# A change to a kernel

A Trainium2 kernel in raw Bass. Each change is traced through the code before it is run; then its result is given, and at the end why.

## The inputs

From the reference program:

~~~python
D_MODEL = 1024
BATCH = 1
SEQ = 256
DEPTH = 1
GRID_W = 64
HEAD_DIM = 64
NA_HEADS = 8
NA_KH_MAX = 8
NA_KW = 16
NA_WIDTH = NA_HEADS * HEAD_DIM
SWA_Q_HEADS = 8
SWA_KV_HEADS = 2
SWA_WINDOW = 128
SWA_BLOCK = 128
SWA_Q_WIDTH = SWA_Q_HEADS * HEAD_DIM
SWA_KV_WIDTH = SWA_KV_HEADS * HEAD_DIM
ROPE_THETA = 500000.0
ROPE_DIM = HEAD_DIM // 4
D_FF = 4 * D_MODEL
IN_WIDTH = 3 * NA_WIDTH + SWA_Q_WIDTH + 2 * SWA_KV_WIDTH + 2 * D_MODEL
IN_SPLITS = [
    NA_WIDTH,
    2 * NA_WIDTH,
    3 * NA_WIDTH,
    3 * NA_WIDTH + SWA_Q_WIDTH,
    3 * NA_WIDTH + SWA_Q_WIDTH + SWA_KV_WIDTH,
    3 * NA_WIDTH + SWA_Q_WIDTH + 2 * SWA_KV_WIDTH,
    3 * NA_WIDTH + SWA_Q_WIDTH + 2 * SWA_KV_WIDTH + D_MODEL,
]
DEEPNORM_ALPHA = (2.0 * DEPTH) ** 0.25
DEEPNORM_BETA = (8.0 * DEPTH) ** -0.25
LN_EPS = 1e-5
MASK_VALUE = -1e30
DEPTH_2 = 2
N_A = DEPTH_2 // 2
N_B = DEPTH_2 - N_A
POOL_WINDOWS = (2, 4, 8, 16)
N_POOL_GROUPS = len(POOL_WINDOWS)
N_KV_HEADS = 4
WINDOW = 128
def setup_inputs(seed=0):
    out = dict(first_inputs(seed))
    for name, value in second_inputs(seed + 1).items():
        if name != "x":
            out[name + "_2"] = value
    return out
def setup_inputs(seed=0):
    import zlib
    import numpy as np
    out = dict(_drawn_inputs(seed))
    spreads = {}
    factors = {'b_in': 6.442,
     'na_rpb': 8.0,
     'swa_sink': 8.0,
     'w_branch_swa': 2.695,
     'b_ff1': 3.956,
     'sinks_2': 3.289,
     'ffn_conv_b_2': 3.724}
    for name, (base, spread) in spreads.items():
        noise = np.random.default_rng([zlib.crc32(name.encode()), seed]).standard_normal(out[name].shape)
        drawn = base * np.exp(spread * noise) if base else spread * noise
        out[name] = __import__('jax').numpy.asarray(drawn.astype(out[name].dtype))
    for name, factor in factors.items():
        out[name] = (out[name] * factor).astype(out[name].dtype)
    return out
~~~

## The kernel

This version passes the check below. Parts that the changes do not touch are left out, as marked.

~~~python
from contextlib import ExitStack
import numpy as np
import concourse.bass as bass
from concourse import mybir
F32 = mybir.dt.float32
F32R = mybir.dt.float32r
BF16 = mybir.dt.bfloat16
I32 = mybir.dt.int32
ALU = mybir.AluOpType
ACT = mybir.ActivationFunctionType
AX_X = mybir.AxisListType.X
P = 128
T = 256
TT = T // P
D = 1024
DC = D // P
HD = 64
# ... lines 18 to 25 left out
ALPHA = float(2.0 ** 0.25)
# ... lines 27 to 33 left out
UNIT = 2048
UC = UNIT // DC
WIDE = UNIT // 2
RING = 3
U_QKV = 0
U_GATE = U_QKV + 9
U_BRANCH = U_GATE + 8
U_WOUT = U_BRANCH + 4
U_FF = U_WOUT + 4
PAIRS1 = F1 // (2 * P)
U_POOL = U_FF + 2 * PAIRS1
U_GLU0 = U_POOL + 1
PAIRS2 = F2 // (2 * P)
U_KV = U_GLU0 + 3 * PAIRS2
U_Q = U_KV + 2
U_WO = U_Q + 4
U_GLU1 = U_WO + 4
N_UNITS = U_GLU1 + 3 * PAIRS2
SWAPS = {U_BRANCH + 1: U_BRANCH + 2, U_BRANCH + 2: U_BRANCH + 1, U_FF + 2 * PAIRS1 - 4: U_FF + 2 * PAIRS1 - 3, U_FF + 2 * PAIRS1 - 3: U_FF + 2 * PAIRS1 - 4}
# ... lines 53 to 59 stand in the diff
    if j == PAIRS2 - 1:
        return base + 3 * j - 2, base + 3 * j - 1
    return (base + 3 * j - 1, base + 3 * j) if j else (base, base + 1)
def glu_kind(n):
    for base in (U_GLU0, U_GLU1):
        for j in range(PAIRS2):
            if n in glu_ups(base, j):
                return base, glu_ups(base, j).index(n)
    return n % RING
JOINT_PAIRS = PAIRS2 - 2
# ... lines 70 to 72 left out
def output_tile_units():
    units = list(range(U_QKV, U_BRANCH))
    units += [U_FF] + [U_FF + 1 + 2 * j for j in range(PAIRS1 - 2)] + [U_FF + 2 * PAIRS1 - 4]
    for base in (U_GLU0, U_GLU1):
# ... lines 77 to 79 left out
UP_INDEX = {n: q for q, n in enumerate(output_tile_units())}
# ... lines 81 to 85 left out
def reads_before(n):
    if n in FF_JOINT_UNITS:
        return UP_INDEX[n]
    if n in FF_LAST_UNITS:
        return UP_INDEX[FF_LAST_UNITS[0]]
    return max([UP_INDEX[m] + 1 for m in UP_INDEX if m < n and glu_kind(m) == glu_kind(n)], default=0)
GATES_PAUSE = (1, 8)
OUT_MOST = 2
LN1, LN2, MIXPRE0, MIXPOST0, FFNPRE0, FFNPOST0, MIXPRE1, MIXPOST1, FFNPRE1, FFNPOST1 = range(10)
S_LN0 = 10
POST = (MIXPOST0, FFNPOST0, MIXPOST1, FFNPOST1)
PRE = (FFNPRE0, MIXPRE1, FFNPRE1)
BOTH = TT
ROOTS = [(LN1, 0), (LN1, 1), (LN2, 0), (MIXPRE0, 0), (LN2, 1), (MIXPRE0, 1), (MIXPOST0, 0), (MIXPOST0, 1),
# ... lines 100 to 102 left out
ROOT = {root: i for i, root in enumerate(ROOTS)}
# ... lines 104 to 108 left out
X_LN0, X_O1, X_MIXED, X_LN1, X_POOL, X_FFN0, X_KV, X_Q, X_O2, X_FFN1 = range(10)
# ... lines 110 to 135 left out
        self.eng, self.sem, self.n, self.offset = eng, sem, 0, 0
# ... lines 137 to 145 left out
class Straight:
# ... lines 147 to 150 left out
    def up(self, q):
# ... lines 152 to 154 left out
class Looped:
# ... lines 156 to 161 left out
    def up(self, q):
# ... lines 163 to 165 left out
STRAIGHT = Straight()
GLU_ROUNDS = (PAIRS2 - 5) // 2
def build(nc, x, w_stream, params, consts, bands, rpb, positions, out):
    ctx = ExitStack()
    with ctx:
        def sb(name, shape, dt=F32):
            return ctx.enter_context(nc.sbuf_tensor(name, shape, dt))
        def sem(name):
            return ctx.enter_context(nc.semaphore(name))
# ... lines 175 to 178 left out
        x_hi = [x_both[s][:, :, 0, :] for s in range(2)]
        x_lo = [x_both[s][:, :, 1, :] for s in range(2)]
# ... lines 181 to 185 left out
        ident = sb("ident", [P, P])
# ... lines 187 to 193 left out
        cos2 = sb("cos2", [P, T])
        sin2 = sb("sin2", [P, T])
        res = sb("res", [P, TT, D])
        proj = sb("proj", [P, 18, T])
# ... lines 198 to 205 left out
        stat = sb("stat", [P, 11, 8])
# ... lines 207 to 232 left out
        band = proj[:, DC + 2:16, :].rearrange("p c n -> p (c n)")[:, 0:len(POOL_WINDOWS) * BAND_W]
        x_tok = gates[:, 0:8, :].rearrange("p (t c) n -> p t (c n)", t=TT)
        xn_tok = gates[:, 8:16, :].rearrange("p (t c) n -> p t (c n)", t=TT)
        pos_i = probs[0][:, 0:T].bitcast(I32)
        tmp_rot = [gates[:, 12:14, :], gates[:, 14:16, :]]
        angle = [scores[0][:, 0:T], scores[0][:, T:2 * T], scores[1][:, 0:T], scores[1][:, T:2 * T]]
        v_tok2 = v_tok[:, :, 0:4 * HD]
# ... lines 240 to 246 stand in the diff
        slot_free = {U_WO + 2: U_WO, U_GLU1 + 1: U_WO}
        def hi_of(n):
            return far_hi[n] if n in far_hi else w_hi[n % RING][:, :]
        def lo_of(n):
            return far_lo[n] if n in far_lo else w_lo[n % RING][:, :]
        def wide(w, c):
            return w.rearrange("p (h c n) -> p h c n", h=2, c=4)[:, :, c % 4, :]
        diff = [*up, aux]
        wout_bank = [[down[0], down[1]], [up[2], up[0]]]
        def row_bank(k):
            return aux if k == MIXPRE1 else down[0]
# ... lines 258 to 271 left out
        w_lo_ready = sem("w_lo_ready")
        unit_done = sem("unit_done")
        up_read = sem("up_read")
        x_hi_ready = sem("x_hi_ready")
        x_ready = sem("x_ready")
# ... lines 277 to 299 left out
        x_turned = sem("x_turned")
# ... lines 301 to 308 left out
        x_new = sem("x_new")
        pre_squared = sem("pre_squared")
        var_ready = sem("var_ready")
        rstd_ready = sem("rstd_ready")
# ... lines 313 to 316 left out
        rot_read = sem("rot_read")
        rot_ready = sem("rot_ready")
        v_turned = sem("v_turned")
        v_ready = sem("v_ready")
# ... lines 321 to 329 left out
        mixed_ready = sem("mixed_ready")
        mask_ready = sem("mask_ready")
        sink_added = sem("sink_added")
        sink_ready = sem("sink_ready")
        wo_done = sem("wo_done")
        down_done = sem("down_done")
# ... lines 336 to 341 stand in the diff
        mid_f32 = sem("mid_f32")
        mid_hi_ready = sem("mid_hi_ready")
        mid_ready = sem("mid_ready")
        diff_done = sem("diff_done")
        out_stored = sem("out_stored")
        block = ctx.enter_context(nc.Block())
        def pcol(name, c, n=1):
            return par[:, PAR[name] + c:PAR[name] + c + n]
# ... lines 350 to 355 left out
        def pair_view(ap):
            return ap.rearrange("p (t n) -> p t n", t=2)
        def twice(ap):
            return ap.unsqueeze(1).to_broadcast([P, 2, T])
        hi_count, at_ = {}, 0
        for f in range(10):
            hi_count[f] = at_
            at_ += 4 if f == X_MIXED else DC
        def hi_ready(fill, c):
            return hi_count[fill] + (c // 2 if fill == X_MIXED else c) + 1
        def tok(buf, t, q):
            return buf[:, t, q * HALF:(q + 1) * HALF]
        def row_half(buf, which, q):
            return buf[:, which, q * HALF:(q + 1) * HALF]
        def sums_of(k):
# ... lines 371 to 376 stand in the diff
        def _(sp):
            for t in range(TT):
                sp.dma_start(x_tok[:, t, :], x[t * P:(t + 1) * P, :]).then_inc(x_landed[t], 16)
            for n in range(RING):
                sp.dma_start(w32[n][:, :], w_stream[n]).then_inc(w_landed[n], 16)
# ... lines 382 to 387 left out
            def load_unit(n):
                sp.wait_ge(w_lo_ready, n - RING + 1)
                for first in (U_WOUT, U_WO):
# ... lines 391 to 407 left out
            for swapped, first_after in STREAM_BREAKS:
                rounds = (swapped - first) // RING
                with sp.Fori(0, rounds) as i:
                    for k in range(RING):
                        s = (first + k) % RING
                        sp.wait_ge(w_lo_ready, first - RING + k + 1 + RING * i)
# ... lines 414 to 419 left out
            for t in range(TT):
                for q in range(2):
                    sp.wait_ge(x_new, 4 * POST.index(FFNPOST1) + 2 * t + q + 1)
                    sp.dma_start(out[t * P:(t + 1) * P, q * HALF:(q + 1) * HALF], tok(res, t, q)).then_inc(out_stored, 16)
            sp.wait_ge(out_stored, 16 * 2 * TT)
        @block.gpsimd
        def _(pool):
# ... lines 427 to 430 left out
            g.memset(ident[:, :], 0.0).then_inc(ident_zero, 1)
# ... lines 432 to 441 left out
            for i, name in enumerate(name for pair in VECTOR_PAIRS for name in pair):
                scale = ALPHA if name in ("ln0_g", "ln0_b", "ln1_g", "ln1_b") else 1.0
# ... lines 444 to 460 left out
            def inverse_root(k, t):
                pool.wait_ge(var_ready, ROOT[k, t] + 1)
                a, n = (0, TT) if t == BOTH else (t, 1)
                g.tensor_tensor(stat[:, k, 2 + a:2 + a + n], stat[:, k, a:a + n], neg_half[:, 0:n], ALU.pow)\
                    .then_inc(rstd_ready, 1)
# ... lines 466 to 514 left out
        def _(act):
# ... lines 516 to 530 left out
            for c in range(DC):
                if c % 2 == 0:
                    act.wait_ge(ln0_turned, c // 2 + 1)
                a.activation(x_hi[X_LN0 % 2][:, c, :], turned_chunk(c), ACT.Identity, bias=pcol("ln0_b", c),
                             scale=pcol("ln0_g", c)).then_inc(x_hi_ready, 1)
# ... lines 536 to 608 left out
            for gr in range(4):
# ... lines 610 to 612 left out
                a.activation(x_hi[X_MIXED % 2][:, 2 * gr:2 * gr + 2, :], raw[:, 2 * gr:2 * gr + 2, :], ACT.Copy,
                             scale=0.5).then_inc(x_hi_ready, 1)
# ... lines 615 to 620 left out
            for c in range(DC):
                if c % 2 == 0:
                    act.wait_ge(x_turned, 4 * TURN_LN1 + c // 2 + 1)
                a.activation(x_hi[X_LN1 % 2][:, c, :], turned_chunk(c), ACT.Identity, bias=pcol("ln1_b", c),
                             scale=pcol("ln1_g", c)).then_inc(x_hi_ready, 1)
# ... lines 626 to 637 left out
            def joint_relu_square(at, n, j):
                act.wait_ge(unit_done, at.unit(n + 1))
                low, tmp = glu_halves(0)[1], pair_view(probs[0][:, :])
# ... lines 641 to 674 left out
            def mean_square(k, t, u, src, done):
                if k in POST:
                    dump = proj[:, 10 + 2 * t + u, :].bitcast(BF16)
                else:
                    dump = pre_junk[2 * t + u]
                a.activation(dump, src, ACT.Square, scale=1.0 / 32.0, accum_out=sums_of(k)[:, t, u:u + 1])\
                    .then_inc(done, 1)
            for t in range(TT):
# ... lines 683 to 685 left out
                if t == 0:
# ... lines 687 to 689 left out
                    a.activation(part, part, ACT.Copy, scale=stat[:, MIXPRE0, 2:3]).then_inc(band_scaled, 1)
            load_rows(row_b, 4, row_b_landed)
            next_split(STRAIGHT, U_FF + 2 * PAIRS1 - 1)
            for c in range(DC):
                if c % 2 == 0:
                    act.wait_ge(diff_done, c // 2 + 1)
                a.activation(x_hi[X_POOL % 2][:, c, :], diff[c // 2][:, (c % 2) * T:(c % 2 + 1) * T], ACT.Copy,
                             scale=pcol("mix_pre0", c)).then_inc(x_hi_ready, 1)
            for t in range(TT):
                for q in range(2):
                    if 2 * t + q < 3:
                        act.wait_ge(pool_done, 2 * t + q + 1)
                    else:
                        act.wait_ge(unit_done, U_POOL + 1)
                    mean_square(MIXPOST0, t, q, down[2 * t + q][:, :], sq_ready)
            next_split(STRAIGHT, U_POOL)
            def fill(k_post, k_pre, fills):
                b = POST.index(k_post)
                for q in range(2):
                    act.wait_ge(x_new, 4 * b + q + 1)
                    mean_square(k_pre, 0, q, tok(res, 0, q), pre_squared)
                name, which = fills[0]
                for c in range(DC):
                    if c % 2 == 0:
                        act.wait_ge(x_turned, 4 * TURN[k_post] + c // 2 + 1)
                    a.activation(x_hi[which % 2][:, c, :], turned_chunk(c), ACT.Copy, scale=pcol(name, c))\
                        .then_inc(x_hi_ready, 1)
                for q in range(2):
                    act.wait_ge(x_new, 4 * b + 2 + q + 1)
                    mean_square(k_pre, 1, q, tok(res, 1, q), pre_squared)
                for name, which in fills[1:]:
                    for c in range(DC):
                        if c % 2 == 0:
                            act.wait_ge(x_ready, DC * fills[0][1] + c + 2)
                        a.activation(x_hi[which % 2][:, c, :], turned_chunk(c), ACT.Copy, scale=pcol(name, c))\
                            .then_inc(x_hi_ready, 1)
            def post_squares(base, n_last, k):
                for t in range(TT):
                    if t:
                        next_split(STRAIGHT, n_last - 1)
                    for q in range(2):
                        if 2 * t + q < 3:
                            act.wait_ge(down_done, DOWN_BASE[base] + 2 * t + q + 1)
                        else:
                            act.wait_ge(unit_done, n_last + 1)
                        mean_square(k, t, q, down[2 * t + q][:, :], sq_ready)
            def glu_pair(at, base, layer, j):
# ... lines 737 to 742 left out
                for kind in range(2):
                    if joint(j):
                        act.wait_ge(unit_done, at.unit(units[kind] + 1))
                        a.activation(pair_view(probs[kind][:, :]), glu_halves(kind)[1], ACT.Copy).then_inc(low_copied, 1)
# ... lines 747 to 750 left out
                    act.wait_ge(up_read, at.up(UP_INDEX[units[kind]] + 1))
# ... lines 752 to 767 left out
                a.activation(mid_hi[2 if ends else j % 2][:, :, :], glu_m, ACT.Copy).then_inc(mid_hi_ready, 1)
                if ends:
                    next_split(at, units[1] + 1)
            def glu(base, layer):
# ... lines 772 to 776 left out
                    at = Looped(i, 4, 2)
                    glu_pair(at, base, layer, 3)
                    glu_pair(at, base, layer, 4)
                for j in range(3 + 2 * GLU_ROUNDS, PAIRS2):
                    glu_pair(STRAIGHT, base, layer, j)
            fill(MIXPOST0, FFNPRE0, [("ffn_pre0", X_FFN0)])
# ... lines 783 to 789 stand in the diff
                return pcol("sink2", h)
            def projected(n, tiles):
                act.wait_ge(unit_done, n + 1)
                a.activation(proj[:, tiles:tiles + 2, :], pair_view(up[n % RING][:, :]), ACT.Copy).then_inc(up_read, 1)
            def exps2(h):
                g = 16 + h
                act.wait_ge(negmax_ready, g + 1)
                act.wait_ge(pt_done, g - 2)
                for t, (lo, hi) in enumerate(spans2):
                    ins = a.activation(probs[g % 3][:, lo:hi], down[h % 2][:, lo:hi], ACT.Exp,
                                       bias=small[:, 0, 2 * g + t:2 * g + t + 1], scale=SCALE,
                                       accum_out=small[:, 1, 2 * g + t:2 * g + t + 1])
                ins.then_inc(p_ready, 1)
            def sinks2(p):
# ... lines 804 to 813 stand in the diff
            projected(U_Q + 1, 6)
            exps2(0)
            exps2(1)
            sinks2(0)
            next_split(STRAIGHT, U_Q + 1)
            for p in range(8):
# ... lines 820 to 825 left out
                if p < 2:
                    projected(U_Q + 2 + p, 8 + 2 * p)
# ... lines 828 to 830 left out
            for t in range(TT):
                for q in range(2):
                    act.wait_ge(*((wo_done, q + 1) if t == 0 else (unit_done, U_WO + q + 3)))
# ... lines 834 to 839 left out
        def _(pe):
# ... lines 841 to 845 left out
            def token_product(out_ap, xh, xl, w, slot, first, last):
                m(out_ap, xl, w_hi[slot][:, w], start=first, stop=False, skip_group_check=True)
                m(out_ap, xh, w_hi[slot][:, w], start=False, stop=False, skip_group_check=True)
                return m(out_ap, xh, w_lo[slot][:, w], start=False, stop=last, skip_group_check=True)
            def wide_product(out_ap, xh, xl, hi, lo, c):
                m(out_ap, xl, wide(hi, c), start=(c == 0), stop=False, skip_group_check=True)
                m(out_ap, xh, wide(hi, c), start=False, stop=False, skip_group_check=True)
                return m(out_ap, xh, wide(lo, c), start=False, stop=(c == DC - 1), skip_group_check=True)
            def tile(at, n, t, fill, chunks_from=None):
                s = n % RING
                if t == 0:
                    pe.wait_ge(w_lo_ready, at.unit(n + 1))
                    if reads_before(n):
                        pe.wait_ge(up_read, at.up(reads_before(n)))
                for c in range(DC):
                    if chunks_from is not None and t == 0:
                        pe.wait_ge(x_ready, chunks_from + c + 1)
                    ins = product(up[s][:, t * T:(t + 1) * T], c * UC + t * P, s, x_hi[fill % 2][:, c, :],
# ... lines 864 to 870 stand in the diff
                    pe.wait_ge(up_read, reads_before(n))
                def term(w, x, c, first, last):
                    for t in range(2):
                        ins = m(up[s][:, t * T:(t + 1) * T], w[:, c * UC + t * P:c * UC + (t + 1) * P], x[:, c, :],
                                start=(first and c == 0 and t == 0), stop=(last and c == DC - 1), skip_group_check=True)
                    return ins
                for c in range(DC):
                    if c % 2 == 0 or fill != X_MIXED:
                        pe.wait_ge(x_hi_ready, hi_ready(fill, c))
                    term(hi_of(n), x_hi[fill % 2], c, True, False)
                    if low == "with":
                        term(lo_of(n), x_hi[fill % 2], c, False, False)
                if low == "second":
                    pe.wait_ge(w_lo_ready, n + 1)
                    for c in range(DC):
                        term(lo_of(n), x_hi[fill % 2], c, False, False)
# ... lines 887 to 892 stand in the diff
                        ins = term(lo_of(n), x_hi[fill % 2], c, False, True)
                ins.then_inc(unit_done, 1)
            def joint_tile(bank, s, t, fill):
                for c in range(0, DC, 2):
                    cols = [slice(k * UC + t * P, k * UC + (t + 1) * P) for k in (c, c + 1)]
                    for k, w in zip((c, c + 1), cols):
                        m(bank, w_hi[s][:, w], x_both[fill % 2][:, k, :, :], start=(k == 0), stop=False,
                          skip_group_check=True)
                    for k, w in zip((c, c + 1), cols):
                        ins = m(bank[:, T:2 * T], w_lo[s][:, w], x_hi[fill % 2][:, k, :], start=False,
                                stop=(k == DC - 1), skip_group_check=True)
                return ins
            def glu_tile(at, n, t, fill, kind, joint):
                s = n % RING
                if t == 0:
                    pe.wait_ge(w_lo_ready, at.unit(n + 1))
                    if reads_before(n):
                        pe.wait_ge(up_read, at.up(reads_before(n)))
# ... lines 911 to 917 left out
                if t == 1:
                    ins.then_inc(unit_done, 1)
            def joint_unit(at, n, fill):
                s = n % RING
                pe.wait_ge(w_lo_ready, at.unit(n + 1))
                pe.wait_ge(up_read, at.up(reads_before(n)))
                for t in range(2):
                    ins = joint_tile(glu_bank(0, t), s, t, fill)
                ins.then_inc(unit_done, 1)
# ... lines 927 to 929 left out
            def first_glu_unit(n, fill):
                pe.wait_ge(w_lo_ready, n + 1)
                if reads_before(n):
                    pe.wait_ge(up_read, reads_before(n))
# ... lines 934 to 938 left out
                for c in range(DC):
                    pe.wait_ge(x_hi_ready, hi_ready(fill, c))
                    term(hi_of(n), x_hi[fill % 2], c, True, False)
                    term(lo_of(n), x_hi[fill % 2], c, False, False)
                for c in range(DC):
                    pe.wait_ge(x_ready, DC * fill + c + 1)
                    ins = term(hi_of(n), x_lo[fill % 2], c, False, True)
                ins.then_inc(unit_done, 1)
# ... lines 947 to 949 left out
            def last_sums(n, pairs):
                for t in range(TT):
                    for k, (slot, ready) in enumerate(pairs):
# ... lines 953 to 955 left out
                        for qs in (((0, 1),) if t == 0 else ((0,), (1,))):
                            whole = [(q, c, slice(c * D + q * HALF, c * D + (q + 1) * HALF)) for q in qs for c in range(2)]
                            for q, c, w in whole:
                                m(down[2 * t + q][:, :], mid_lo[slot][:, c, ts], w_hi[sl][:, w], start=False, stop=False,
                                  skip_group_check=True)
                                m(down[2 * t + q][:, :], mid_hi[slot][:, c, ts], w_hi[sl][:, w], start=False, stop=False,
                                  skip_group_check=True)
                            pe.wait_ge(w_lo_ready, n + k + 1)
# ... lines 964 to 968 left out
                        if t == 1:
                            ins.then_inc(unit_done, 1)
            def sum_unit(at, n, j, slots, first):
                s = n % RING
                pe.wait_ge(w_lo_ready, at.unit(n + 1))
# ... lines 974 to 980 left out
                ins.then_inc(unit_done, 1)
            def spread(k):
                pe.wait_ge(rstd_ready, ROOT[k, BOTH] + 1)
                if PRE.index(k):
                    pe.wait_ge(rows_ready, PRE.index(k))
                for t in range(TT):
                    ins = m(row_bank(k)[:, t * P:(t + 1) * P], stat[:, k, 2 + t:3 + t].to_broadcast([P, P]), ident[:, :],
                            start=True, stop=True, skip_group_check=True)
                ins.then_inc(rows_done, 1)
# ... lines 990 to 1001 left out
            def turn_new(k_post):
                b = POST.index(k_post)
                pe.wait_ge(x_new, 4 * b + 1)
                turn_half(res, 0, 0, False)
                if k_post == FFNPOST0:
                    keep_busy(aux, 7)
                if k_post != MIXPOST1:
                    pe.wait_ge(post_gained, {MIXPOST0: 4, FFNPOST0: 8}[k_post])
                pe.wait_ge(x_new, 4 * b + 2)
                turn_half(res, 0, 1, False)
                if k_post == MIXPOST1:
                    keep_busy(wo_bank[0][0], 8)
                pe.wait_ge(x_new, 4 * b + 3)
                turn_half(res, 1, 0, True)
                pe.wait_ge(x_new, 4 * b + 4)
                turn_half(res, 1, 1, True)
# ... lines 1018 to 1076 left out
            def attend_pair(h, chunk, fill, v, plan):
# ... lines 1078 to 1082 left out
                for k, (kc, src, width, q0) in enumerate(plan):
                    for half in range(2):
                        ins = m(bank[half * HD:(half + 1) * HD, q0:q0 + width], v(half, kc),
                                probs_t[half][:, src:src + width], start=(k == 0), stop=(k == len(plan) - 1),
                                skip_group_check=True)
# ... lines 1088 to 1166 left out
            for n in (U_WOUT, U_WOUT + 1):
                wout_tile(n, 0)
                wout_tile(n, 1).then_inc(unit_done, 1)
            for n in (U_WOUT + 2, U_WOUT + 3):
                wout_tile(n, 0).then_inc(wout_done, 1)
            for n in (U_WOUT + 2, U_WOUT + 3):
                wout_tile(n, 1).then_inc(unit_done, 1)
# ... lines 1174 to 1198 left out
            pe.wait_ge(mid_ready, PAIRS1 - 2)
# ... lines 1200 to 1203 left out
            pe.wait_ge(up_read, UP_INDEX[U_GLU0])
# ... lines 1205 to 1219 left out
            pe.wait_ge(w_lo_ready, n + 1)
# ... lines 1221 to 1228 left out
            for t in range(TT):
                for gr in range(len(POOL_WINDOWS)):
                    if t == 0:
                        pe.wait_ge(x_ready, DC * X_POOL + 2 * gr + 2)
# ... lines 1233 to 1235 left out
            ins.then_inc(unit_done, 1)
            keep_busy(aux, 13)
            turn_new(MIXPOST0)
            def glu(base, fill, k_pre):
# ... lines 1240 to 1244 left out
                def units(at, j):
                    glu_unit(at, base + 3 * j - 1, fill, 0)
                    glu_unit(at, base + 3 * j, fill, 1)
                    pe.wait_ge(mid_ready, PAIRS1 + PAIRS2 * layer + at.pair(j))
# ... lines 1249 to 1255 left out
                for j in (PAIRS2 - 2, PAIRS2 - 1):
                    for kind, n in enumerate(glu_ups(base, j)):
                        glu_unit(STRAIGHT, n, fill, kind, False)
                made = PAIRS1 + PAIRS2 * (layer + 1)
                pe.wait_ge(mid_ready, made - 2)
# ... lines 1261 to 1287 stand in the diff
            causal = [(0, 0, P), (P, 1, T)]
            causal_turn = [(0, 0), (P, P), (2 * P, 2 * P)]
            causal_attend = [(0, 0, T, 0), (1, T, P, P)]
            def score2(h):
                if h % 4 == 0:
                    pe.wait_ge(rot_ready, 3 + 2 + h // 4)
                if h == 0:
                    pe.wait_ge(x_new, 4 * POST.index(FFNPOST0) + 4)
# ... lines 1296 to 1298 left out
                for k, (col, t, keys) in enumerate(causal):
                    for half in range(2):
                        rows_ = slice(half * HD, (half + 1) * HD)
                        m(down[half][:, col:col + keys], proj[rows_, 4 + h // 2, t * P:(t + 1) * P],
                          proj[rows_, h // 8, 0:keys], start=(k == 0), stop=False, skip_group_check=True)
                for half in range(2):
                    m(down[half][:, 0:P + T], ident_bf[:, :], mask2_bf[:, :], start=False, stop=True,
                      skip_group_check=True).then_inc(s_done, 1)
# ... lines 1307 to 1311 left out
            def out_chunk(q, c, t):
                n = U_WO + c // 4 * 2 + q
                pe.wait_ge(w_lo_ready, n + 1)
                pe.wait_ge(rot_read, (6, 8)[q])
                pe.wait_ge(x_ready, DC * X_O2 + c + 1)
                ins = wide_product(wo_bank[t][q][:, :], x_hi[X_O2 % 2][:, c, t * P:(t + 1) * P],
                                   x_lo[X_O2 % 2][:, c, t * P:(t + 1) * P], hi_of(n), lo_of(n), c)
                if t == 1 and c % 4 == 3:
                    ins.then_inc(unit_done, 1)
# ... lines 1321 to 1327 left out
            def query_half(t, half):
                n = U_Q + 3
                s = n % RING
                if t == 0 and half == 0:
                    pe.wait_ge(w_lo_ready, n + 1)
                    pe.wait_ge(up_read, reads_before(n))
                for c in range(4 * half, 4 * half + 4):
                    ins = product(up[s][:, t * T:(t + 1) * T], c * UC + t * P, s, x_hi[X_Q % 2][:, c, :],
                                  x_lo[X_Q % 2][:, c, :], c == 0, c == DC - 1)
# ... lines 1337 to 1342 stand in the diff
                if p + 1 < 8:
# ... lines 1344 to 1350 stand in the diff
                    partners(U_Q + 3, 10)
                if p == 3:
                    out_pair(1, 0)
                turn(16 + 2 * p, causal_turn)
                if p == 0:
                    pe.wait_ge(rot_read, 5)
# ... lines 1357 to 1374 left out
        def _(dve):
            v = nc.vector
            chain = Chain(dve, dve_chain)
            def split(at, n):
                s = n % RING
                dve.wait_ge(w_hi_ready, at.unit(n + 1))
                v.tensor_tensor(lo_of(n), w32[s][:, :], hi_of(n).bitcast(F32), ALU.subtract).then_inc(w_lo_ready, 1)
# ... lines 1382 to 1386 left out
            for t in range(TT):
# ... lines 1388 to 1392 left out
                v.tensor_scalar(stat[:, S_LN0, t:t + 1], mv[:, t, 1:2], LN_EPS, None, ALU.add).then_inc(ln0_var, 1)
            for t in range(TT):
                dve.wait_ge(ln0_rstd, t + 1)
                v.tensor_scalar(xn_tok[:, t, :], x_tok[:, t, :], mv[:, t, 0:1], stat[:, S_LN0, 2 + t:3 + t],
                                ALU.subtract, ALU.mult).then_inc(xn_ready, 1)
            split(STRAIGHT, 0)
            def lower_affine(name, which):
                before = {X_LN0: 0, X_LN1: DC}[which]
                for c in range(0, DC, 2):
                    dve.wait_ge(x_hi_ready, hi_ready(which, c + 1))
                    for k in (c, c + 1):
                        v.scalar_tensor_tensor(out=h_feat[:, k, :], in0=turned_chunk(k), scalar=pcol(name + "_g", k),
                                               in1=x_hi[which % 2][:, k, :].bitcast(F32), op0=ALU.mult,
                                               op1=ALU.subtract).then_inc(h_ready, 1)
                    for k in (c, c + 1):
                        dve.wait_ge(h_ready, before + k + 1)
                        v.tensor_scalar(x_lo[which % 2][:, k, :], h_feat[:, k, :], pcol(name + "_b", k), None, ALU.add)\
                            .then_inc(x_ready, 1)
# ... lines 1411 to 1414 left out
            def rotary_angles():
# ... lines 1416 to 1429 left out
                v.tensor_scalar(angle[1], angle[2], -1.0, float(np.pi / 2), ALU.mult, ALU.add).then_inc(angle_ready, 1)
                v.tensor_scalar(half_gate_bias[:, :], pcol("b_in", 18, 16), 0.5, None, ALU.mult)
                v.tensor_scalar(neg_sink1[:, :], pcol("sink1", 0, HEADS_SWA), -1.0, None, ALU.mult)
                v.tensor_scalar(neg_sink2[:, :], pcol("sink2", 0, HEADS_2), -1.0, None, ALU.mult).then_inc(small_ready, 1)
            def values_out(r, bank, dst, tiles, col=0):
                dve.wait_ge(v_turned, r)
                src = bank[:, col:col + tiles * T].rearrange("p (a k c) -> p a k c", a=tiles, k=TT)
                v.tensor_copy(dst, src).then_inc(v_ready, 1)
            def rotate(r, bank, tiles, count, cos, sin):
                dve.wait_ge(rot_done, r)
                src = bank[:, 0:count * T].rearrange("p (t n) -> p t n", t=count)
                t_ = tmp_rot[r % 2][:, 0:count, :]
                v.tensor_tensor(t_, src, sin.unsqueeze(1).to_broadcast([P, count, T]), ALU.mult).then_inc(rot_read, 1)
                chain.link(v.tensor_tensor(proj[:, tiles:tiles + count, :], proj[:, tiles:tiles + count, :],
                                           cos.unsqueeze(1).to_broadcast([P, count, T]), ALU.mult))
                dve.wait_ge(rot_read, r)
                v.tensor_tensor(proj[:, tiles:tiles + count, :], proj[:, tiles:tiles + count, :], t_, ALU.add)\
                    .then_inc(rot_ready, 1)
            def v_dst(buf, first, tiles):
                return buf[:, :, first * P:(first + tiles) * P].rearrange("p k (a c) -> p a k c", a=tiles)
# ... lines 1450 to 1471 left out
            def scores_out(h, bias, spans, neg_sink, width):
# ... lines 1473 to 1475 left out
                dst, src = scores[h % 2][:, 0:width], down[h % 2][:, 0:width]
                if width == 2 * T:
                    dst, src = pair_view(dst), pair_view(src)
# ... lines 1479 to 1492 left out
            def denominators(h, with_sink):
                dve.wait_ge(p_ready, h + 1)
                src = small[:, 1, 2 * h:2 * h + 2]
                if with_sink:
                    chain.link(v.tensor_tensor(small[:, 3, 2 * h:2 * h + 2], src, small[:, 2, 2 * h:2 * h + 2], ALU.add))
                    src = small[:, 3, 2 * h:2 * h + 2]
# ... lines 1499 to 1576 left out
            def lower(fills):
                for name, which in fills:
                    for c in range(DC):
                        dve.wait_ge(x_hi_ready, hi_count[which] + (c | 1) + 1)
                        v.scalar_tensor_tensor(out=x_lo[which % 2][:, c, :], in0=turned_chunk(c), scalar=pcol(name, c),
                                               in1=x_hi[which % 2][:, c, :].bitcast(F32), op0=ALU.mult,
                                               op1=ALU.subtract).then_inc(x_ready, 1)
# ... lines 1584 to 1689 left out
            for c in range(DC):
                dve.wait_ge(x_hi_ready, hi_ready(X_POOL, c | 1))
                v.scalar_tensor_tensor(out=x_lo[X_POOL % 2][:, c, :], in0=diff[c // 2][:, (c % 2) * T:(c % 2 + 1) * T],
                                       scalar=pcol("mix_pre0", c), in1=x_hi[X_POOL % 2][:, c, :].bitcast(F32),
                                       op0=ALU.mult, op1=ALU.subtract).then_inc(x_ready, 1)
            def add_normed(k, t):
                b = POST.index(k)
                dve.wait_ge(rstd_ready, ROOT[(k, t) if (k, t) in ROOT else (k, BOTH)] + 1)
                for q in range(2):
                    v.scalar_tensor_tensor(out=tok(res, t, q), in0=tok(s_tok, t, q), scalar=stat[:, k, 2 + t:3 + t],
                                           in1=tok(res, t, q), op0=ALU.mult, op1=ALU.add).then_inc(x_new, 1)
# ... lines 1701 to 1703 left out
            def post_sums(k, banks, buf, which, landed):
                b = POST.index(k)
                dve.wait_ge(*landed)
                if b:
                    dve.wait_ge(x_new, 4 * b)
# ... lines 1709 to 1729 left out
            def glu_pair(at, base, layer, j, k_pre):
# ... lines 1731 to 1733 left out
                for kind in range(2):
# ... lines 1735 to 1740 left out
                    else:
                        dve.wait_ge(unit_done, at.unit(n + 1))
                    v.tensor_tensor(u, upper, twice(rows[k_pre % 2][:, 0:T]), ALU.mult).then_inc(up_read, 1)
# ... lines 1744 to 1746 left out
                    dve.wait_ge(up_read, at.up(UP_INDEX[n] + 1))
# ... lines 1748 to 1758 left out
                if j >= PAIRS2 - 2:
                    dve.wait_ge(gelu_ready, first + j + 1)
                    dve.wait_ge(conv_ready, first + j + 1)
                    dve.wait_ge(mid_ready, PAIRS1 + first + j)
                    v.tensor_tensor(glu_m, glu_g, glu_c[1], ALU.mult).then_inc(mid_f32, 1)
                    dve.wait_ge(mid_f32, first + j + 1)
                dve.wait_ge(mid_hi_ready, PAIRS1 + at.pair(first + j + 1))
# ... lines 1766 to 1771 left out
            def glu(base, layer, k_pre):
                variance(k_pre, BOTH, (pre_squared, 4 * PRE.index(k_pre) + 8))
                dve.wait_ge(rstd_ready, ROOT[k_pre, BOTH] + 1)
# ... lines 1775 to 1779 left out
                    at = Looped(i, 4, 2)
                    chain.enter(i, 8)
                    glu_pair(at, base, layer, 3, k_pre)
                    glu_pair(at, base, layer, 4, k_pre)
                chain.leave(GLU_ROUNDS)
                for j in range(3 + 2 * GLU_ROUNDS, PAIRS2):
# ... lines 1786 to 1808 stand in the diff
                g = 16 + h
                dve.wait_ge(s_done, g + 1)
                for t, (lo, hi) in enumerate(((0, P), (P, P + T))):
                    ins = v.tensor_reduce(small[:, 0, 2 * g + t:2 * g + t + 1], down[h % 2][:, lo:hi], AX_X, ALU.max,
                                          negate=True)
                chain.link(ins)
                v.tensor_scalar(small[:, 0, 2 * g:2 * g + 2], small[:, 0, 2 * g:2 * g + 2], SCALE, neg_sink2[:, h:h + 1],
                                ALU.mult, ALU.min).then_inc(negmax_ready, 1)
            def sinks2(p):
                g = 16 + 2 * p
                dve.wait_ge(negmax_ready, g + 2)
                v.tensor_tensor(small[:, 2, 2 * g:2 * g + 4].rearrange("p (h t) -> p h t", h=2),
                                small[:, 0, 2 * g:2 * g + 4].rearrange("p (h t) -> p h t", h=2),
                                pcol("sink2", 2 * p, 2).unsqueeze(2).to_broadcast([P, 2, 2]), ALU.add).then_inc(sink_added, 1)
# ... lines 1823 to 1935 left out
def pool_bands():
    tok, out = np.arange(T)[:, None], np.arange(T)[None, :]
# ... lines 1938 to 1966 left out
~~~

## The check

Each version is built for the chip and then run in the instruction-level simulator with its race detector on. The run must end, and the outputs must be finite and agree with the reference within bounds. A version can fail by a data race, a semaphore race, a deadlock, NaN or inf, wrong values, a read of memory that it has not written, or a refusal by the build. The simulator fills memory that was never written with NaN and refuses most reads of bytes that still belong to an earlier tile.

## Change 1, to the kernel above

~~~diff
--- before.py
+++ after.py
@@ -53,7 +53,8 @@
 for _base in (U_GLU0, U_GLU1):
     _at = _base + 3 * (PAIRS2 - 2) + 1
     SWAPS.update({_at: _at + 1, _at + 1: _at + 2, _at + 2: _at})
-STREAM_BREAKS = ((U_BRANCH + 1, U_FF), (U_FF + 2 * PAIRS1 - 4, U_POOL), (U_GLU0 + 3 * PAIRS2 - 5, U_KV), (U_WO, U_GLU1), (U_GLU1 + 3 * PAIRS2 - 5, N_UNITS))
+SWAPS.update({U_KV: U_KV + 1, U_KV + 1: U_KV})
+STREAM_BREAKS = ((U_BRANCH + 1, U_FF), (U_FF + 2 * PAIRS1 - 4, U_POOL), (U_GLU0 + 3 * PAIRS2 - 5, U_Q), (U_WO, U_GLU1), (U_GLU1 + 3 * PAIRS2 - 5, N_UNITS))
 def stream_unit(n):
     return SWAPS.get(n, n)
 def glu_ups(base, j):
@@ -240,7 +241,8 @@
         ups = ctx.enter_context(nc.psum_tensor("ups", [P, RING + 1, 2 * T], F32))
         up = [ups[:, b, :] for b in (0, 2, 3)]
         aux = ups[:, 1, :]
-        down = [ctx.enter_context(nc.psum_tensor(f"down{b}", [P, 2 * T], F32)) for b in range(4)]
+        downs = ctx.enter_context(nc.psum_tensor("downs", [P, 4, 2 * T], F32))
+        down = [downs[:, b, :] for b in (0, 2, 1, 3)]
         wo_bank = [[up[U_WO % RING], up[(U_WO + 1) % RING]], [aux, up[(U_WO + 2) % RING]]]
         far_hi = {U_WO + 2: x_both[X_Q % 2][:, 0:DC // 2, :, :].rearrange("p c s n -> p (c s n)")}
         far_lo = {U_WO + 2: x_both[X_Q % 2][:, DC // 2:DC, :, :].rearrange("p c s n -> p (c s n)")}
@@ -336,6 +338,9 @@
         glu_ready = sem("glu_ready")
         conv_first = sem("conv_first")
         low_copied = sem("low_copied")
+        kv_turned = sem("kv_turned")
+        kv_hi_ready = sem("kv_hi_ready")
+        kv_lo_ready = sem("kv_lo_ready")
         ff_squared = sem("ff_squared")
         conv_ready = sem("conv_ready")
         gelu_ready = sem("gelu_ready")
@@ -371,6 +376,10 @@
             return square_sums[:, k, :].rearrange("p (t u) -> p t u", t=TT)
         def turned_chunk(c):
             return down[c // 2][:, (c % 2) * T:(c % 2 + 1) * T]
+        def turned_token(c, t):
+            return down[2 * t + c // 4][:, c % 4 * P:(c % 4 + 1) * P]
+        def turned_tokens(c):
+            return downs[:, c // 4 * 2:c // 4 * 2 + 2, c % 4 * P:(c % 4 + 1) * P]
         DOWN_BASE = {U_FF: 0, U_GLU0: 3, U_GLU1: 6}
         TURN = {MIXPOST0: 1, FFNPOST0: 2, MIXPOST1: 3}
         @block.sync
@@ -783,7 +792,25 @@
             load_rows(row_a, 5, row_a_landed)
             glu(U_GLU0, 0)
             post_squares(U_GLU0, U_GLU0 + 3 * PAIRS2 - 1, FFNPOST0)
-            fill(FFNPOST0, MIXPRE1, [("kv_g", X_KV), ("mix_pre1", X_Q)])
+            for c in range(DC):
+                if c % 4 == 0:
+                    act.wait_ge(kv_turned, c // 4 + 1)
+                a.activation(x_hi[X_KV % 2][:, c, 0:P], turned_token(c, 0), ACT.Copy, scale=pcol("kv_g", c))\
+                    .then_inc(kv_hi_ready, 1)
+            for c in range(DC):
+                if c % 4 == 0:
+                    act.wait_ge(x_turned, 4 * TURN[FFNPOST0] + c // 2 + 2)
+                a.activation(x_hi[X_KV % 2][:, c, P:T], turned_token(c, 1), ACT.Copy, scale=pcol("kv_g", c))\
+                    .then_inc(x_hi_ready, 1)
+            for t in range(TT):
+                for q in range(2):
+                    act.wait_ge(x_new, 4 * POST.index(FFNPOST0) + 2 * t + q + 1)
+                    mean_square(MIXPRE1, t, q, tok(res, t, q), pre_squared)
+            for c in range(DC):
+                if c % 4 == 0:
+                    act.wait_ge(x_ready, DC * X_KV + c + 4)
+                a.activation(pair_view(x_hi[X_Q % 2][:, c, :]), turned_tokens(c), ACT.Copy, scale=pcol("mix_pre1", c))\
+                    .then_inc(x_hi_ready, 1)
             spans2 = [(0, P), (P, P + T)]
             ACT_SPLITS = {0: U_Q + 2, 2: U_Q + 3, 4: U_WO, 5: U_WO + 1, 6: U_WO + 2}
             def sink2(h):
@@ -804,10 +831,15 @@
                 g = 16 + 2 * p
                 act.wait_ge(sink_added, p + 1)
                 a.activation(small[:, 2, 2 * g:2 * g + 4], small[:, 2, 2 * g:2 * g + 4], ACT.Exp).then_inc(sink_ready, 1)
-            projected(U_KV, 0)
+            act.wait_ge(unit_done, U_KV + 1)
+            act.wait_ge(rstd_ready, ROOT[MIXPRE1, BOTH] + 1)
+            for kc in range(TT):
+                ins = a.activation(v_tok2[:, kc, :], up[U_KV % RING][:, kc * UC:(kc + 1) * UC], ACT.Copy,
+                                   scale=stat[:, MIXPRE1, 2 + kc:3 + kc])
+            ins.then_inc(up_read, 1)
             next_split(STRAIGHT, U_KV - 1)
             next_split(STRAIGHT, U_KV)
-            projected(U_KV + 1, 2)
+            projected(U_KV + 1, 0)
             next_split(STRAIGHT, U_KV + 1)
             projected(U_Q, 4)
             next_split(STRAIGHT, U_Q)
@@ -864,7 +896,7 @@
                                   x_lo[fill % 2][:, c, :], c == 0, c == DC - 1)
                 if t == 1:
                     ins.then_inc(unit_done, 1)
-            def first_unit(n, fill, low="with"):
+            def first_unit(n, fill, low="with", ahead_of_low=None):
                 s = n % RING
                 pe.wait_ge(*((w_lo_ready, n + 1) if low == "with" else (w_hi_ready, n + 1)))
                 if reads_before(n):
@@ -887,6 +919,8 @@
                 for c in range(DC):
                     pe.wait_ge(x_ready, DC * fill + c + 1)
                     ins = term(hi_of(n), x_lo[fill % 2], c, False, low != "last")
+                if ahead_of_low is not None:
+                    ahead_of_low()
                 if low == "last":
                     pe.wait_ge(w_lo_ready, n + 1)
                     for c in range(DC):
@@ -1261,27 +1295,48 @@
                 sum_unit(STRAIGHT, base + 3 * PAIRS2 - 3, PAIRS2 - 3, 2, False)
                 last_sums(base + 3 * PAIRS2 - 2, [((PAIRS2 - 2) % 2, made - 1), (2, made)])
             glu(U_GLU0, X_FFN0, FFNPRE0)
-            turn_new(FFNPOST0)
+            def turn_token(t, q):
+                pe.wait_ge(x_new, 4 * POST.index(FFNPOST0) + 2 * t + q + 1)
+                for c in range(4 * q, 4 * q + 4):
+                    ins = nc.tensor.transpose(turned_token(c, t), res[:, t, c * P:(c + 1) * P], ident[:, :])
+                    if t and c % 2:
+                        ins.then_inc(x_turned, 1)
+                if t == 0:
+                    ins.then_inc(kv_turned, 1)
+            def value_term(t, c, x, w):
+                return m(up[U_KV % RING][:, t * UC:(t + 1) * UC], x[X_KV % 2][:, c, t * P:(t + 1) * P],
+                         w[:, c * UC:(c + 1) * UC], start=(t == 0 and c == 0 and x is x_hi and w is v_hi),
+                         stop=(c == DC - 1 and x is x_lo), skip_group_check=True)
+            v_hi, v_lo = hi_of(U_KV), lo_of(U_KV)
+            turn_token(0, 0)
+            turn_token(0, 1)
+            pe.wait_ge(w_lo_ready, U_KV + 1)
+            pe.wait_ge(up_read, reads_before(U_KV))
+            for c in range(DC):
+                pe.wait_ge(kv_hi_ready, c + 1)
+                value_term(0, c, x_hi, v_hi)
+                value_term(0, c, x_hi, v_lo)
+            turn_token(1, 0)
+            turn_token(1, 1)
+            for c in range(DC):
+                pe.wait_ge(x_hi_ready, hi_ready(X_KV, c))
+                value_term(1, c, x_hi, v_hi)
+                value_term(1, c, x_hi, v_lo)
+            for c in range(DC):
+                pe.wait_ge(kv_lo_ready, c + 1)
+                value_term(0, c, x_lo, v_hi)
+            for c in range(DC):
+                pe.wait_ge(x_ready, DC * X_KV + c + 1)
+                ins = value_term(1, c, x_lo, v_hi)
+            ins.then_inc(unit_done, 1)
             def partners(n, first_tile):
                 pe.wait_ge(up_read, UP_INDEX[n] + 1)
                 for t in range(2):
                     ins = m(up[n % RING][:, t * T:(t + 1) * T], ccol("perm2", 0, P), proj[:, first_tile + t, :],
                             start=(t == 0), stop=True, skip_group_check=True)
                 ins.then_inc(rot_done, 1)
-            first_unit(U_KV, X_KV)
-            tile(STRAIGHT, U_KV + 1, 0, X_KV)
-            spread(MIXPRE1)
-            partners(U_KV, 0)
-            tile(STRAIGHT, U_KV + 1, 1, X_KV)
-            tile(STRAIGHT, U_Q, 0, X_Q, DC * X_Q)
-            pe.wait_ge(up_read, UP_INDEX[U_KV + 1] + 1)
-            for tl in range(2):
-                for kc in range(TT):
-                    ins = nc.tensor.transpose(down[2][:, tl * T + kc * P:tl * T + (kc + 1) * P],
-                                              proj[:, 2 + tl, kc * P:(kc + 1) * P], ident[:, :])
-            ins.then_inc(v_turned, 1)
-            tile(STRAIGHT, U_Q, 1, X_Q)
-            pe.wait_ge(rot_read, 4)
+            first_unit(U_KV + 1, X_KV, "last", lambda: spread(MIXPRE1))
+            first_unit(U_Q, X_Q, "last", lambda: partners(U_KV + 1, 0))
             tile(STRAIGHT, U_Q + 1, 0, X_Q)
             partners(U_Q, 4)
             tile(STRAIGHT, U_Q + 1, 1, X_Q)
@@ -1337,6 +1392,7 @@
                 if t == 1 and half == 1:
                     ins.then_inc(unit_done, 1)
             score2(0)
+            pe.wait_ge(rot_read, 4)
             tile(STRAIGHT, U_Q + 2, 0, X_Q)
             partners(U_Q + 1, 6)
             for p in range(8):
@@ -1344,7 +1400,7 @@
                     score2(2 * p + 2)
                 if p == 0:
                     tile(STRAIGHT, U_Q + 2, 1, X_Q)
-                    pe.wait_ge(v_ready, 5)
+                    pe.wait_ge(up_read, UP_INDEX[U_KV] + 1)
                 if p == 1:
                     partners(U_Q + 2, 8)
                 if p == 2:
@@ -1786,23 +1842,27 @@
                     glu_pair(STRAIGHT, base, layer, j, k_pre)
             glu(U_GLU0, 0, FFNPRE0)
             post_sums(FFNPOST0, down_bank, row_b, 0, (row_b_landed, 32))
-            lower([("kv_g", X_KV)])
+            for t in range(TT):
+                for c in range(DC):
+                    dve.wait_ge(*((x_hi_ready, hi_count[X_KV] + (c | 3) + 1) if t else (kv_hi_ready, (c | 3) + 1)))
+                    v.scalar_tensor_tensor(out=x_lo[X_KV % 2][:, c, t * P:(t + 1) * P], in0=turned_token(c, t),
+                                           scalar=pcol("kv_g", c), in1=x_hi[X_KV % 2][:, c, t * P:(t + 1) * P].bitcast(F32),
+                                           op0=ALU.mult, op1=ALU.subtract).then_inc(x_ready if t else kv_lo_ready, 1)
             dve.wait_ge(w_lo_ready, U_GLU0 + 3 * PAIRS2 + 1)
             next_split(STRAIGHT, U_GLU0 + 3 * PAIRS2 - 2)
             variance(MIXPRE1, BOTH, (pre_squared, 4 * PRE.index(MIXPRE1) + 8))
-            lower([("mix_pre1", X_Q)])
+            for c in range(DC):
+                dve.wait_ge(x_hi_ready, hi_count[X_Q] + (c | 3) + 1)
+                v.scalar_tensor_tensor(out=pair_view(x_lo[X_Q % 2][:, c, :]), in0=turned_tokens(c),
+                                       scalar=pcol("mix_pre1", c), in1=pair_view(x_hi[X_Q % 2][:, c, :]).bitcast(F32),
+                                       op0=ALU.mult, op1=ALU.subtract).then_inc(x_ready, 1)
             next_split(STRAIGHT, U_GLU0 + 3 * PAIRS2 - 1)
             next_split(STRAIGHT, U_KV)
             rows_out(MIXPRE1)
             for table in (cos2, sin2):
                 ins = v.tensor_tensor(table[:, :], table[:, :], rows[MIXPRE1 % 2][:, 0:T], ALU.mult)
             chain.link(ins)
-            rotate(4, up[U_KV % RING], 0, 2, cos2[:, :], sin2[:, :])
-            dve.wait_ge(v_turned, 4)
-            src = down[2][:, 0:2 * T].rearrange("p (a k c) -> p a k c", a=2, k=TT)
-            for kc in range(TT):
-                v.tensor_scalar(v_dst(v_tok2, 0, 2)[:, :, kc, :], src[:, :, kc, :],
-                                stat[:, MIXPRE1, 2 + kc:3 + kc], None, ALU.mult).then_inc(v_ready, 1)
+            rotate(4, up[(U_KV + 1) % RING], 0, 2, cos2[:, :], sin2[:, :])
             next_split(STRAIGHT, U_KV + 1)
             rotate(5, up[U_Q % RING], 4, 2, cos2[:, :], sin2[:, :])
             def maxima(h):
~~~

### Trace

1. The hunks in order.
- SWAPS exchanges `U_KV` and `U_KV + 1`; the third stream break ends at `U_Q`.
- The four `down` banks become one tensor `downs` [P,4,512], with `down` = banks 0,2,1,3.
- Three new semaphores: `kv_turned`, `kv_hi_ready`, `kv_lo_ready`.
- `turned_token` and `turned_tokens` are new views of `down`.
- ACT: `fill(FFNPOST0, ...)` becomes token-half fills, then four squares, then paired X_Q fills. The V copy goes straight into `v_tok2`; `projected(U_KV + 1, 0)` now makes K.
- PE: `first_unit` gains a callback. `turn_new(FFNPOST0)` becomes `turn_token`. `value_term` is added, the V transposes go, and the `rot_read` 4 wait and the `v_ready` wait move or change.
- DVE: lowering goes by token halves, then by pairs. `rotate(4)` moves to the `U_KV + 1` bank, and the V scaling is removed.

2. Bank map. `turned_token(c, t)` is `down[2*t + c//4]`. For c=0 that gives down[0]=bank 0 (t=0) and down[2]=bank 1 (t=1); `turned_tokens(0)` takes banks 0:2. For c=7 it gives down[1]=bank 2 and down[3]=bank 3, and the slice takes 2:4, columns 384:512. The two views agree. `ups` holds 4 banks and `downs` 4, eight in all.

3. Does `turn_token` overwrite sums still being read? down[2t+q] holds the sum of token tile t, half q. It is read by the ACT squares and by the DVE gain into `s_tok`. `turn_token(t, q)` waits `x_new` at 4b+2t+q+1. That increment comes from `add_normed`, which reads `tok(s_tok, t, q)` and first waits `rstd_ready` of tile t, hence the squares of that tile. The old order wrote down[2] and down[3] after tile 0 only and so needed `post_gained`; now they wait for tile 1's own `x_new`. The gain lines are left out, but `in0=tok(s_tok, t, q)` needs the gain first, and the change leaves `post_sums` as it was in the passing kernel. The removed `post_gained` wait leaves no hole.

4. Turn counts. PE increments `kv_turned` at c=3 and c=7 of t=0; ACT waits 1 at c=0 and 2 at c=4. For t=1, `if t and c % 2` adds 2 per half, 4 in all. With TURN=2 the base is 8: ACT waits 8+0+2=10 at c=0 and 8+2+2=12 at c=4. Each wait covers a whole bank. The later base for MIXPOST1, 12, is kept.

5. Bank collisions, which the Trainium skill's PSUM page forbids even for two reads on one bank and quadrant.
- ACT reads bank 0 while PE writes bank 2.
- DVE's t=0 lowering waits `(c | 3) + 1`, that is 4 then 8, so ACT has left the bank.
- PE starts t=1 after waiting `kv_hi_ready` 8 and writes banks 1 and 3, while DVE may read banks 0 and 2.
- ACT's X_Q read of banks 0 and 1 waits `x_ready` 48+4, after DVE's t=1 chunks 0..3, and so after all of its t=0.
- At c=4 ACT waits 56 and takes banks 2 and 3; DVE's X_Q chunks 0..3 wait `hi_count[X_Q]+4`, on banks 0 and 1.

No pair meets. `score2(0)` waits `rot_ready` 5, later on DVE than its last lowering.

6. Fill counts. `x_hi_ready` gets 8 for X_KV (t=1 only) and 8 for X_Q, as `hi_count` expects; `x_ready` gets 8 for each. The t=0 halves have semaphores of their own. PE waits both 8s in the value terms, so `first_unit(U_KV + 1, X_KV, ...)` reads complete buffers. `pre_squared` still gets four increments.

7. Value product. `m(out, lhsT, rhs)`: stationary x [128 features, 128 tokens], moving w 256 columns, out [128 tokens, 256] at t*256. The `start` flag is true once: t=0, c=0, `x_hi`, `v_hi`. By the PSUM page it clears the bank's bits, so the t=1 half's first write overwrites and later ones add. Does `w is v_hi` hold? Both calls pass the same object bound before the loops. Every start=False write to this bank belongs to this unit; the transposes in between go to `downs`. Terms are hi·hi, hi·lo, lo·hi for both halves, all before `unit_done`.

8. V copy. ACT waits `unit_done` and `rstd_ready` for MIXPRE1, then writes `v_tok2[:, kc, :]` from columns kc*256 with scale `stat[:, MIXPRE1, 2+kc]`. Tokens lie on partitions, so the scale is per token, and columns are the 256 features in the order the old `v_dst` produced. One `up_read` follows the second copy, keeping UP_INDEX order V, K, Q. PE waits for that count before attention, in place of `v_ready` 5.

9. Weight stream. U_KV now loads the old V unit, U_KV+1 the old K. Rounds after the new break: (U_WO−U_Q)//3 = 1 with one unit over. The remainder code is left out, but the break from U_POOL already had length 3*PAIRS2−4, which leaves 2 over, so remainders are served. The new swap touches no key of the GLU cycle, which ends at U_KV−3.

10. The `up` banks. V is in up[U_KV%3]; U_Q+1 reuses it and `reads_before` demands V's `up_read`. K and its partners use the next bank; U_Q+2 reuses that one, and `pe.wait_ge(rot_read, 4)` now stands just before it. DVE's read of U_Q's partners raises `rot_read` to 5, awaited before U_Q+3. `spread` writes `aux`, apart from the open accumulation, so the callback clears no bits there.

11. Deadlock question: who waits for whom around `spread`? PE needs `rstd_ready` from GpSimd's `inverse_root`, which needs DVE's `variance`, which needs ACT's squares; those need only `x_new` and fills already fed by PE. ACT's V copy needs unit U_KV, finished before `spread`, and the same root. ACT then makes the next weights and K's projection, which needs unit U_KV+1; that needs `w_lo_ready`, from the DVE split before `variance`. In `first_unit(U_Q)`, `partners` needs K's `up_read`; ACT's work before it depends on U_KV and U_KV+1 only. U_Q's low weights come from DVE after the X_Q lowering, before `rows_out`. No cycle appears, though `next_split` bodies are left out.

12. Operands. DVE's lowering has one PSUM input; `in1` and out are SBUF [P,2,128]. ACT reads [P,2,128] across two banks, partitions in dim 0 only, and the Trainium skill's advanced page allows multi-bank reads. `x_both[0]` was last read for X_POOL, long ordered through PE's `kv_turned`.

13. Weighing. No printed line gives a fault. The riskiest access is the paired read of `turned_tokens`, closed by `act.wait_ge(x_ready, DC * X_KV + c + 4)` together with DVE's `(c | 3) + 1`. Next comes reuse of the K bank, closed by the moved `rot_read` wait. What remains uncertain is in left-out lines: the load remainder, `next_split` and the `pre_junk` aliases. The forecast is a pass.

Verdict before the run: it passes the check (chance of passing: 86 in 100).

### Result

The version passed the check. It also gave the right result on a Trainium2 chip.

## Why change 1 passed

A near version failed with a data race:

~~~text
PsumBankConflict: PSUM bank conflict (core 0): Activation READ(downs) and the earlier PE WRITE(downs) both use PSUM bank 4, partitions 0-31, and nothing orders them: the earlier instruction is PE instruction #3464 and engine Activation is only synchronized with PE instructions through #3462.
Prior Instruction I-5203 :  PE Matmult out=[dt.float32@downs_set+384:[[2048, 128], [1, 128]]] in=[dt.float32@ident_set:[[128, 128], [1, 128]], dt.float32@res_set+384:[[2048, 128], [1, 128]]] start_tensor_calc=True stop_tensor_calc=True is_transpose=True tile_size=(128, 128) tile_position=(0, 0)  update:S[kv_turned]++1
[cut]
~~~

From that version to this one:

~~~diff
--- before.py
+++ after.py
@@ -243,5 +243,5 @@
         aux = ups[:, 1, :]
         downs = ctx.enter_context(nc.psum_tensor("downs", [P, 4, 2 * T], F32))
-        down = [downs[:, b, :] for b in range(4)]
+        down = [downs[:, b, :] for b in (0, 2, 1, 3)]
         wo_bank = [[up[U_WO % RING], up[(U_WO + 1) % RING]], [aux, up[(U_WO + 2) % RING]]]
         far_hi = {U_WO + 2: x_both[X_Q % 2][:, 0:DC // 2, :, :].rearrange("p c s n -> p (c s n)")}
@@ -380,5 +380,5 @@
             return down[2 * t + c // 4][:, c % 4 * P:(c % 4 + 1) * P]
         def turned_tokens(c):
-            return downs.rearrange("p (t q) n -> p t q n", t=TT)[:, :, c // 4, c % 4 * P:(c % 4 + 1) * P]
+            return downs[:, c // 4 * 2:c // 4 * 2 + 2, c % 4 * P:(c % 4 + 1) * P]
         DOWN_BASE = {U_FF: 0, U_GLU0: 3, U_GLU1: 6}
         TURN = {MIXPOST0: 1, FFNPOST0: 2, MIXPOST1: 3}
@@ -794,11 +794,11 @@
             post_squares(U_GLU0, U_GLU0 + 3 * PAIRS2 - 1, FFNPOST0)
             for c in range(DC):
-                if c % 2 == 0:
-                    act.wait_ge(kv_turned, c // 2 + 1)
+                if c % 4 == 0:
+                    act.wait_ge(kv_turned, c // 4 + 1)
                 a.activation(x_hi[X_KV % 2][:, c, 0:P], turned_token(c, 0), ACT.Copy, scale=pcol("kv_g", c))\
                     .then_inc(kv_hi_ready, 1)
             for c in range(DC):
-                if c % 2 == 0:
-                    act.wait_ge(x_turned, 4 * TURN[FFNPOST0] + c // 2 + 1)
+                if c % 4 == 0:
+                    act.wait_ge(x_turned, 4 * TURN[FFNPOST0] + c // 2 + 2)
                 a.activation(x_hi[X_KV % 2][:, c, P:T], turned_token(c, 1), ACT.Copy, scale=pcol("kv_g", c))\
                     .then_inc(x_hi_ready, 1)
@@ -808,6 +808,6 @@
                     mean_square(MIXPRE1, t, q, tok(res, t, q), pre_squared)
             for c in range(DC):
-                if c % 2 == 0:
-                    act.wait_ge(x_ready, DC * X_KV + c + 2)
+                if c % 4 == 0:
+                    act.wait_ge(x_ready, DC * X_KV + c + 4)
                 a.activation(pair_view(x_hi[X_Q % 2][:, c, :]), turned_tokens(c), ACT.Copy, scale=pcol("mix_pre1", c))\
                     .then_inc(x_hi_ready, 1)
@@ -1300,6 +1300,8 @@
                 for c in range(4 * q, 4 * q + 4):
                     ins = nc.tensor.transpose(turned_token(c, t), res[:, t, c * P:(c + 1) * P], ident[:, :])
-                    if c % 2:
-                        ins.then_inc(x_turned if t else kv_turned, 1)
+                    if t and c % 2:
+                        ins.then_inc(x_turned, 1)
+                if t == 0:
+                    ins.then_inc(kv_turned, 1)
             def value_term(t, c, x, w):
                 return m(up[U_KV % RING][:, t * UC:(t + 1) * UC], x[X_KV % 2][:, c, t * P:(t + 1) * P],
@@ -1843,5 +1845,5 @@
             for t in range(TT):
                 for c in range(DC):
-                    dve.wait_ge(*((x_hi_ready, hi_count[X_KV] + c + 1) if t else (kv_hi_ready, c + 1)))
+                    dve.wait_ge(*((x_hi_ready, hi_count[X_KV] + (c | 3) + 1) if t else (kv_hi_ready, (c | 3) + 1)))
                     v.scalar_tensor_tensor(out=x_lo[X_KV % 2][:, c, t * P:(t + 1) * P], in0=turned_token(c, t),
                                            scalar=pcol("kv_g", c), in1=x_hi[X_KV % 2][:, c, t * P:(t + 1) * P].bitcast(F32),
@@ -1851,5 +1853,5 @@
             variance(MIXPRE1, BOTH, (pre_squared, 4 * PRE.index(MIXPRE1) + 8))
             for c in range(DC):
-                dve.wait_ge(x_hi_ready, hi_count[X_Q] + (c | 1) + 1)
+                dve.wait_ge(x_hi_ready, hi_count[X_Q] + (c | 3) + 1)
                 v.scalar_tensor_tensor(out=pair_view(x_lo[X_Q % 2][:, c, :]), in0=turned_tokens(c),
                                        scalar=pcol("mix_pre1", c), in1=pair_view(x_hi[X_Q % 2][:, c, :]).bitcast(F32),
~~~

The change could most easily have broken at the `downs` banks, which PE writes as token-half transposes while ACT and DVE read them. In the near version, PE incremented `kv_turned` after every second transpose, and ACT waited `c // 2 + 1`. Four chunks of one token half share a bank, so ACT could read chunks 0 and 1 while PE was still writing chunks 2 and 3 there. The message shows this: a PE transpose with output at `downs_set+384` (the fourth 128-column chunk of a bank) carries `S[kv_turned]++1`, and ACT is synchronized only through #3462, two instructions before #3464. The skill's PSUM page states the rule: two engines may not access one bank and quadrant at once, even at disjoint columns.

In this version `kv_turned` rises once per bank, and ACT waits `c // 4 + 1`. For the second half, `c // 2 + 2` covers the whole bank. DVE's `(c | 3) + 1` waits until ACT has left the bank, and ACT's `c + 4` waits until DVE has. The order `(0, 2, 1, 3)` puts both token halves of one chunk group in adjacent banks, so a paired read is one slice of two banks, both finished by that group's waits; the near version's view took the same group's banks two apart, and the message shows no fault from that. The other waits' failures alone are not run.

The trace in hindsight. The forecast was right. Steps 4 and 5 decided it: each wait covers a whole bank, as the near version's message demands. Step 2's bank map supports them and recounts correctly. Steps 3, 9 and 11 leaned on left-out lines: the gain into `s_tok`, the load remainder and `next_split`. Step 13 also left the `pre_junk` aliases open. The pass settles these doubts for the simulator, and the right result on the chip agrees.

To carry over. When a handoff between engines is refined to chunks that share a PSUM bank, check that every wait covers the last access by the other engine to that whole bank and quadrant, reads included, not just the chunk read.
